# A change to a kernel

A Trainium2 kernel in Tile for eight cores. Each change is traced through the code before it is run; then its result is given, and at the end why.

## The inputs

From the reference program:

~~~python
D_MODEL = 1024
BATCH = 1
SEQ = 1024
DEPTH = 2
HEAD_DIM = 64
D_ATTN = D_MODEL // 2
ATTN_HEADS = D_ATTN // HEAD_DIM
Q_BLOCK = 128
D_CONV = D_MODEL // 4
CONV_K = 3
D_POOL = D_MODEL // 4
POOL_WINDOWS = (2, 4, 8, 16)
POOL_GROUPS = len(POOL_WINDOWS)
POOL_GROUP_DIM = D_POOL // POOL_GROUPS
POOL_OUT_DIM = D_MODEL // POOL_GROUPS
N_BRANCHES = 3
D_FF = -(-8 * D_MODEL // (3 * 256)) * 256
EPS = 1e-6
IN_SIZES = (D_ATTN, D_ATTN, D_ATTN, ATTN_HEADS, D_CONV, D_CONV, D_CONV, D_POOL, N_BRANCHES * D_MODEL)
D_IN = sum(IN_SIZES)
IN_SPLITS = tuple(int(v) for v in np.cumsum(IN_SIZES)[:-1])
kernel_name = "fox_conv_pool_gated_hybrid"
_drawn_inputs = setup_float32
def setup_float32(seed: int = 0) -> dict:
    key = jax.random.key(0)
    ks = jax.random.split(key, 16)
    nrm = lambda k, shape, fan_in: jax.random.normal(k, shape, jnp.float32) * (fan_in ** -0.5)
    return {
        "x": jax.random.normal(ks[0], (BATCH, SEQ, D_MODEL), jnp.float32),
        "norm_mix_g": 1.0 + 0.02 * jax.random.normal(ks[1], (DEPTH, D_MODEL), jnp.float32),
        "w_in": nrm(ks[2], (DEPTH, D_MODEL, D_IN), D_MODEL),
        "forget_b": jax.random.uniform(ks[3], (DEPTH, ATTN_HEADS), jnp.float32, 2.0, 5.0),
        "q_norm_g": 1.0 + 0.02 * jax.random.normal(ks[4], (DEPTH, HEAD_DIM), jnp.float32),
        "k_norm_g": 1.0 + 0.02 * jax.random.normal(ks[5], (DEPTH, HEAD_DIM), jnp.float32),
        "w_attn_out": nrm(ks[6], (DEPTH, D_ATTN, D_MODEL), D_ATTN),
        "conv_w": nrm(ks[7], (DEPTH, CONV_K, D_CONV), CONV_K),
        "w_conv_out": nrm(ks[8], (DEPTH, D_CONV, D_MODEL), D_CONV),
        "pool_w": nrm(ks[9], (DEPTH, POOL_GROUPS, POOL_GROUP_DIM, POOL_OUT_DIM), POOL_GROUP_DIM),
        "pool_scale": 1.0 + 0.1 * jax.random.normal(ks[10], (DEPTH, D_MODEL), jnp.float32),
        "w_o": nrm(ks[11], (DEPTH, D_MODEL, D_MODEL), D_MODEL),
        "norm_ffn_g": 1.0 + 0.02 * jax.random.normal(ks[12], (DEPTH, D_MODEL), jnp.float32),
        "w_ffn_in": nrm(ks[13], (DEPTH, D_MODEL, 2 * D_FF), D_MODEL),
        "w_ffn_out": nrm(ks[14], (DEPTH, D_FF, D_MODEL), D_FF),
    }
def setup_float32(seed=0):
    import zlib
    import numpy as np
    out = dict(_drawn_inputs(seed))
    spreads = {}
    factors = {'q_norm_g': 8.0, 'k_norm_g': 8.0, 'norm_ffn_g': 3.173}
    for name, (base, spread) in spreads.items():
        noise = np.random.default_rng([zlib.crc32(name.encode()), seed]).standard_normal(out[name].shape)
        drawn = base * np.exp(spread * noise) if base else spread * noise
        out[name] = __import__('jax').numpy.asarray(drawn.astype(out[name].dtype))
    for name, factor in factors.items():
        out[name] = (out[name] * factor).astype(out[name].dtype)
    return out
def setup_inputs():
    return {k: jnp.asarray(v).astype(jnp.bfloat16) for k, v in setup_float32(0).items()}
~~~

## The kernel

This version passes the check below. Parts that the changes do not touch are left out, as marked.

~~~python
import numpy as np
import ml_dtypes
from concourse import mybir
import concourse.bass as bass
BF = mybir.dt.bfloat16
F32 = mybir.dt.float32
FH = mybir.dt.float16
I32 = mybir.dt.int32
AF = mybir.ActivationFunctionType
ALU = mybir.AluOpType
AX = mybir.AxisListType
EPS = 1e-6
# ... lines 13 to 19 left out
def _consts():
    i = np.arange(128)
    ident = np.eye(128)
    triu = (i[:, None] <= i[None, :]).astype(np.float64)
# ... lines 24 to 28 left out
    ones = np.ones((128, 128))
    base = np.concatenate([ident, triu, sh1, sh2, co1, co2, mask, ones], axis=1)
    bands = np.zeros((8, 128, 384))
    for core in range(8):
# ... lines 33 to 38 left out
        first = np.where((d >= 0) & (d < w), 1.0 / cnt, 0.0) - ident
        bands[core] = np.concatenate([cur, prev, first], axis=1)
    return base.astype(ml_dtypes.bfloat16), bands.astype(ml_dtypes.bfloat16)
def kernel(tc, ins, outs):
# ... lines 43 to 50 left out
    W = es.enter_context(tc.sbuf_pool(name="w", bufs=1))
    P = es.enter_context(tc.sbuf_pool(name="p", bufs=1))
    PS = es.enter_context(tc.psum_pool(name="ps", bufs=1))
    pid = nc.sync.partition_id()
    dma = nc.sync.dma_start
    last_pe = [None]
    def matmul(*a, **k):
        last_pe[0] = nc.tensor.matmul(*a, **k)
        return last_pe[0]
    def transpose(*a):
        last_pe[0] = nc.tensor.transpose(*a)
        return last_pe[0]
    def bank(name, dt=F32):
        return PS.tile([128, 512 if dt == F32 else 1024], dt, name=name, tag="b", bufs=8)
    pend = deque()
# ... lines 66 to 82 stand in the diff
    cbv = base_d[:, :].rearrange("p (a b) -> p a b", a=8)
    nc.scalar.dma_start(out=CB[:, 0, :], in_=cbv[:, 0, :])
    ident, triu, sh1, sh2, co1, co2, maskn, ones = [CB[:, i, :] for i in range(8)]
    gvec = W.tile([128, 4, 8], BF, name="gvec")
    def load_g(i):
        src = ins["norm_mix_g" if i < 2 else "norm_ffn_g"][i % 2].rearrange("(k p) -> p k", p=128)
        return nc.scalar.dma_start(out=gvec[:, i, :], in_=src)
    load_g(0)
    nc.scalar.dma_start(out=CB[:, 1:8, :], in_=cbv[:, 1:8, :])
    wt = {}
    bands = W.tile([128, 3, 128], BF, name="bands")
    def load_weights(l, which):
# ... lines 95 to 154 stand in the diff
            src = ins["w_ffn_out"][l].rearrange("(r q) d -> r q d", q=352)
# ... lines 156 to 167 stand in the diff
    for c in range(2):
        nc.gpsimd.memset(actp[c][96:128, 2], 0.0)
    Zt = [W.tile([128, 5, 32], BF, name=f"Z{c}") for c in range(2)]
    nc.gpsimd.memset(Zt[0][:, 0, :], 0.0)
    def exchange(dst, src, stream, **pat):
        with tc.collective(replica_groups=GROUPS, shared_outs=[dst], sems=1, stream=stream) as cc:
            (recv,) = cc.sems
            inc = cc.remote_dma_broadcast_einops(dst, src, remote_sem=recv, **pat)
            cc.wait_inc(recv, inc, acquire=[dst])
            return cc.last_trigger
    def allgather(dst, src, stream):
        return exchange(dst, src, stream, repeat="R p f -> S p R f")
    def alltoall(dst, src, stream):
        return exchange(dst, src, stream, rearrange="R p S f -> S p R f")
    hT, NS = {}, {}
    MAGIC = float(0x5F3759DF + 0x40000000 - 0x400000)
# ... lines 184 to 188 left out
        for _ in range(2):
# ... lines 190 to 192 left out
    def gather_h(c, h):
        H = P.tile([128, 8, 512], FH, name="H", tag=f"H{c}")
        trig = allgather(H[:], h[:].rearrange("p k t -> p (k t)"), f"s{c}")
        hT[c] = H[:].rearrange("p r (k t) -> p r k t", k=8)
        return trig
    def update_norm(c, gi, pos, scale):
        x = xT[c]
        sq = P.tile([128, 8, 64], BF, name="sq", tag=f"sq{c}")
        xg = P.tile([128, 8, 64], F32, name="xg", tag=f"xg{c}")
        for hf in range(2):
            hs = slice(4 * hf, 4 * hf + 4)
# ... lines 204 to 210 stand in the diff
        sq, xg = NS[c]
        ps = bank("nps")
        for k in range(8):
            matmul(ps[:, 0:64], ones, sq[:, k, :], start=(k == 0), stop=(k == 7))
        w = P.tile([128, 64], F32, name="nv", tag=f"nv{c}")
        y = P.tile([128, 64], F32, name="ny", tag=f"ny{c}")
        t = P.tile([128, 64], F32, name="nt", tag=f"nt{c}")
        nc.vector.tensor_scalar(out=w[:], in0=ps[:, 0:64], scalar1=-0.5 / 1024, scalar2=-0.5 * EPS,
                                op0=ALU.mult, op1=ALU.add)
        rsqrt_neghalf(w[:], y[:], t[:])
# ... lines 221 to 287 stand in the diff
        cw = wt["cw", l]
# ... lines 289 to 312 stand in the diff
            alltoall(RXg[c][:].rearrange("p r j t -> p r (j t)"), gp[:].rearrange("p r j t -> p r (j t)"), f"s{c}")
    def G_small(c, l):
        T = Tt[c]
        ZJ = Ut[c, "z"]
        smf = wt["smf", l]
# ... lines 318 to 325 stand in the diff
        pt = bank("pqk", FH)
        qn = QN[c]
        for t in range(4):
            transpose(pt[:, t * 128:(t + 1) * 128], qn[:, 2 * t:2 * t + 2, :].rearrange("p a d -> p (a d)"), idh[:])
        nc.scalar.activation(qaug[0:64, sl], pt[0:64, 0:512], AF.Copy)
        nc.vector.tensor_scalar(out=kaug[0:64, sl], in0=pt[64:128, 0:512], scalar1=smf[64:128, 0:1], scalar2=None,
                                op0=ALU.mult)
# ... lines 333 to 413 stand in the diff
    def M_pre(c):
        RP = RXp[c]
# ... lines 416 to 431 stand in the diff
            ycp, ya = bank("ycp"), bank("ya")
            for mm_ in range(4):
                m = hf * 4 + mm_
                o = slice(256 + mm_ * 64, 320 + mm_ * 64)
                matmul(ycp[:, o], wt["p", l][:, m // 2, (m % 2) * 128:(m % 2) * 128 + 128], Dk[:, m // 2, :],
                       start=True, stop=True)
            for mm_ in range(4):
                m = hf * 4 + mm_
                o = slice(mm_ * 64, mm_ * 64 + 64)
                for k in range(2):
                    matmul(ycp[:, o], wt["c", l][:, k, m * 128:(m + 1) * 128], Uk[:, k, :], start=(k == 0), stop=(k == 1))
            for mm_ in range(4):
                m = hf * 4 + mm_
                o = slice(mm_ * 64, mm_ * 64 + 64)
                for k in range(4):
                    matmul(ya[:, o], wt["a", l][:, k, m * 128:(m + 1) * 128], Ak[:, k, :], start=(k == 0), stop=(k == 3))
            hs = slice(4 * hf, 4 * hf + 4)
            ms = [P.tile([128, 4, 64], BF, name=f"m{b}", tag=f"m{b}", bufs=2) for b in range(3)]
            mg = P.tile([128, 4, 64], BF, name="mg", tag=f"mg{c}{hf}")
            srcs = (ya[:, 0:256], ycp[:, 0:256], ycp[:, 256:512])
            for b in (2, 1, 0):
                nc.vector.scalar_tensor_tensor(out=ms[b][:], in0=RG[:, hs, b, :], scalar=1.0,
                                               in1=srcs[b].rearrange("p (m t) -> p m t", m=4), op0=ALU.add, op1=ALU.mult)
                if b == 1:
# ... lines 456 to 462 stand in the diff
        for hf in range(2):
            for m in range(8):
                for k in range(4):
                    matmul(pos[m // 4][:, (m % 4) * 64:(m % 4) * 64 + 64],
                           wt["o", l][:, hf * 4 + k, m * 128:(m + 1) * 128], mgs[hf][:, k, :],
# ... lines 468 to 474 stand in the diff
        H = hT[c]
        n = 128 if j < 2 else 96
        js = slice(j * 128, j * 128 + n)
        if h == 0:
            FB[c] = [bank("pgt")]
# ... lines 480 to 490 stand in the diff
            th = P.tile([128, 512], BF, name="th", tag="th", bufs=2)
            nc.scalar.activation(th[0:n], pg[0:n], AF.Tanh, scale=0.5)
            s = P.tile([128, 512], F32, name="s", tag="s", bufs=2)
            nc.vector.scalar_tensor_tensor(out=s[0:n], in0=th[0:n], scalar=1.0, in1=pg[0:n], op0=ALU.add, op1=ALU.mult)
            nc.vector.scalar_tensor_tensor(out=actp[c][0:n, j, :, :], in0=s[0:n].rearrange("p (s t) -> p s t", s=8),
                                           scalar=0.5, in1=pu[0:n].rearrange("p (s t) -> p s t", s=8),
                                           op0=ALU.mult, op1=ALU.mult)
# ... lines 498 to 507 stand in the diff
                matmul(pfs[m // 4][:, (m % 4) * 64:(m % 4) * 64 + 64], wt["fo", l][0:n, r, j, m * 128:(m + 1) * 128],
# ... lines 509 to 515 stand in the diff
            update_norm(c, 1, pfs, 1.0)
    def final(c, h, pf):
        xb = P.tile([128, 4, 64], BF, name="xb", tag=f"xb{c}{h}")
        nc.vector.tensor_tensor(out=xb[:], in0=pf[:, 0:256].rearrange("p (m t) -> p m t", m=4),
                                in1=xT[c][:, 4 * h:4 * h + 4], op=ALU.add)
        pt = bank("po", BF)
        for k in range(4):
            q = k // 2
            transpose(pt[q * 64:q * 64 + 64, (k % 2) * 128:(k % 2) * 128 + 128], xb[:, k, :], ident)
        fo = P.tile([128, 256], BF, name="fo", tag=f"fo{c}{h}")
        nc.vector.tensor_copy(fo[:], pt[:, 0:256])
        if h == 0:
            FINS[c] = P.tile([128, 2, 8, 256], BF, name="FIN", tag=f"H{c}")
        FIN = FINS[c][:, h]
        allgather(FIN, fo[:], f"s{c}")
        for q in range(2):
            eng = nc.sync if q == 0 else nc.scalar
            f0 = h * 512 + q * 256
            eng.dma_start(out=out[0, c * 512:(c + 1) * 512, f0:f0 + 256].rearrange("(r t) f -> t r f", t=64),
                          in_=FINS[c][q * 64:q * 64 + 64, h])
# ... lines 536 to 554 stand in the diff
    for k in range(8):
        transpose(pt0[:, k * 128:(k + 1) * 128], X0[:, k * 128:(k + 1) * 128], ident)
# ... lines 557 to 654 stand in the diff
~~~

## The check

Each version is built for the chip and then run in the instruction-level simulator with its race detector on. The run must end, and the outputs must be finite and agree with the reference within bounds. A version can fail by a data race, a semaphore race, a deadlock, NaN or inf, wrong values, a read of memory that it has not written, or a refusal by the build. The simulator fills memory that was never written with NaN and refuses most reads of bytes that still belong to an earlier tile. Tile gives a tile its slot at its first write; tiles of one tag take their slots in the order in which the code first writes them, while other ready work may be reordered; a deadlock over slots is found when the kernel is built.

## Change 1, to the kernel above

~~~diff
--- before.py
+++ after.py
@@ -66,17 +66,29 @@
     def after(inst, on):
         tc.add_manual_dep(inst.ins, on.ins.name,
                           mybir.DependencyInfo(mybir.DependencyClass.Sync, mybir.DependencyReason.DATA), reason="pace")
-    def pace(n=1):
-        for _ in range(n):
-            if not pend:
-                return
-            i = pend.popleft()()
+    budget = [0.0]
+    PE_SHARE = 0.6
+    def pace(us):
+        if not pend:
+            budget[0] = 0.0
+            return
+        budget[0] += us * PE_SHARE
+        while pend and budget[0] >= pend[0][0]:
+            cost, fn, _ = pend.popleft()
+            budget[0] -= cost
+            i = fn()
+            if last_pe[0] is not None:
+                after(i, last_pe[0])
+    def need(*key):
+        while any(p[2] == key for p in pend):
+            i = pend.popleft()[1]()
             if last_pe[0] is not None:
                 after(i, last_pe[0])
     def flush():
         while pend:
-            pend.popleft()()
-    X0 = P.tile([128, 1024], BF, name="X0", tag="E", bufs=2)
+            pend.popleft()[1]()
+    XS = P.tile([128, 4096], BF, name="XS", tag="EB")
+    X0 = XS[:, 0:1024]
     for c in range(2):
         dma(out=X0[c * 64:(c + 1) * 64, :], in_=ins["x"][0, bass.ds(pid * 64 + c * 512, 64), :])
     CB = W.tile([128, 8, 128], BF, name="CB")
@@ -95,60 +107,60 @@
         wi = ins["w_in"]
         def cols(off, n):
             return wi[l, :, bass.ds(pid * n + off, n)].rearrange("(k p) f -> p k f", p=128)
-        def q(**kw):
-            pend.append(lambda: dma(**kw))
+        def q(us, **kw):
+            pend.append((us, lambda: dma(**kw), (which, l)))
         if which == "tok":
             t = W.tile([128, 8, 321], BF, name=f"wtok{l}", tag="wtok")
             sm = W.tile([128, 4], BF, name=f"sm{l}", tag="sm")
             cw = W.tile([128, 3, 32], BF, name=f"cw{l}", tag="cw")
             smf = W.tile([128, 2], F32, name=f"smf{l}", tag="smf")
             for j in range(3):
-                q(out=t[:, :, j * 64:(j + 1) * 64], in_=cols(512 * j, 64))
+                q(0.73, out=t[:, :, j * 64:(j + 1) * 64], in_=cols(512 * j, 64))
             for j in range(4):
-                q(out=t[:, :, 192 + 32 * j:224 + 32 * j], in_=cols(1544 + 256 * j, 32))
-            q(out=t[:, :, 320:321], in_=cols(1536, 1))
-            q(out=sm[64:128, 0:1], in_=ins["q_norm_g"][l].rearrange("(p o) -> p o", o=1))
-            q(out=sm[64:128, 1:2], in_=ins["k_norm_g"][l].rearrange("(p o) -> p o", o=1))
-            q(out=sm[:, 2:3], in_=ins["forget_b"][l:l + 1, :].broadcast_to([128, 1]))
+                q(0.45, out=t[:, :, 192 + 32 * j:224 + 32 * j], in_=cols(1544 + 256 * j, 32))
+            q(0.45, out=t[:, :, 320:321], in_=cols(1536, 1))
+            q(0.05, out=sm[64:128, 0:1], in_=ins["q_norm_g"][l].rearrange("(p o) -> p o", o=1))
+            q(0.05, out=sm[64:128, 1:2], in_=ins["k_norm_g"][l].rearrange("(p o) -> p o", o=1))
+            q(0.05, out=sm[:, 2:3], in_=ins["forget_b"][l:l + 1, :].broadcast_to([128, 1]))
             def fin():
                 i = dma(out=cw[:], in_=ins["conv_w"][l:l + 1].broadcast_to([128, 3, 32]))
                 nc.vector.scalar_tensor_tensor(out=smf[64:128, 0:1], in0=sm[64:128, 0:1], scalar=0.125,
                                                in1=sm[64:128, 1:2], op0=ALU.mult, op1=ALU.mult)
                 nc.vector.tensor_copy(smf[:, 1:2], sm[:, 2:3])
                 return i
-            pend.append(fin)
+            pend.append((0.2, fin, (which, l)))
             wt["tok", l], wt["cw", l], wt["smf", l] = t, cw, smf
         elif which == "gate":
             t = W.tile([128, 3, 8, 128], BF, name=f"wg{l}", tag="wg")
             for b in range(3):
-                q(out=t[:, b], in_=cols(2568 + 1024 * b, 128))
+                q(1.5, out=t[:, b], in_=cols(2568 + 1024 * b, 128))
             wt["gate", l] = t
         elif which == "mix":
             pw = W.tile([64, 4, 256], BF, name=f"pw{l}", tag="pw")
-            sc = P.tile([64, 1024], BF, name=f"psc{l}", tag="ET", bufs=2)
+            sc = W.tile([64, 1024], BF, name=f"psc{l}", tag="psc")
             cv = W.tile([128, 2, 1024], BF, name=f"wc{l}", tag="wc")
             a = W.tile([128, 4, 1024], BF, name=f"wa{l}", tag="wa")
             o = W.tile([128, 8, 1024], BF, name=f"wo{l}", tag="wo")
-            q(out=pw[:], in_=ins["pool_w"][l].rearrange("g p f -> p g f"))
+            q(0.4, out=pw[:], in_=ins["pool_w"][l].rearrange("g p f -> p g f"))
             def fin():
                 i = dma(out=sc[:], in_=ins["pool_scale"][l:l + 1, :].broadcast_to([64, 1024]))
                 nc.vector.tensor_tensor(out=pw[:], in0=pw[:], in1=sc[:].rearrange("p (g f) -> p g f", g=4), op=ALU.mult)
                 return i
-            pend.append(fin)
-            q(out=cv[:], in_=ins["w_conv_out"][l].rearrange("(k p) f -> p k f", p=128))
+            pend.append((0.2, fin, (which, l)))
+            q(1.5, out=cv[:], in_=ins["w_conv_out"][l].rearrange("(k p) f -> p k f", p=128))
             wa = ins["w_attn_out"][l].rearrange("(k p) f -> p k f", p=128)
             for k in range(0, 4, 2):
-                q(out=a[:, k:k + 2], in_=wa[:, k:k + 2])
+                q(1.5, out=a[:, k:k + 2], in_=wa[:, k:k + 2])
             wo = ins["w_o"][l].rearrange("(k p) f -> p k f", p=128)
             for k in range(0, 8, 2):
-                q(out=o[:, k:k + 2], in_=wo[:, k:k + 2])
+                q(1.5, out=o[:, k:k + 2], in_=wo[:, k:k + 2])
             wt["a", l], wt["c", l], wt["p", l], wt["o", l] = a, cv, pw, o
         elif which == "fi":
             t = W.tile([128, 8, 2, 352], BF, name=f"wfi{l}", tag="wfi")
             for h in range(2):
                 src = ins["w_ffn_in"][l, :, bass.ds(pid * 352 + 2816 * h, 352)].rearrange("(k p) f -> p k f", p=128)
                 for k in range(0, 8, 4):
-                    q(out=t[:, k:k + 4, h, :], in_=src[:, k:k + 4])
+                    q(1.1, out=t[:, k:k + 4, h, :], in_=src[:, k:k + 4])
             wt["fi", l] = t
         elif which == "fo":
             t = W.tile([128, 8, 3, 1024], BF, name=f"wfo{l}", tag="wfo")
@@ -156,12 +168,18 @@
             for r in range(0, 8, 2):
                 for j in range(3):
                     n = 128 if j < 2 else 96
-                    q(out=t[0:n, r:r + 2, j, :], in_=src[r:r + 2, j * 128:j * 128 + n, :].rearrange("r p d -> p r d"))
+                    q(1.5, out=t[0:n, r:r + 2, j, :], in_=src[r:r + 2, j * 128:j * 128 + n, :].rearrange("r p d -> p r d"))
             wt["fo", l] = t
     xT = [W.tile([128, 8, 64], F32, name=f"xT{c}") for c in range(2)]
-    kaug = W.tile([66, 1024], FH, name="kaug")
-    qaug = W.tile([66, 1024], FH, name="qaug")
+    kaug = W.tile([98, 1024], FH, name="kaug")
+    qaug = W.tile([98, 1024], FH, name="qaug")
+    Tt = [W.tile([128, 4, 256], BF, name=f"T{c}") for c in range(2)]
+    nc.gpsimd.memset(qaug[64:96, :], 0.0)
     nc.gpsimd.memset(qaug[64:66, :], 32.0)
+    nc.gpsimd.memset(kaug[64:96, :], 0.0)
+    nc.gpsimd.memset(kaug[96:98, :], -32.0)
+    for c in range(2):
+        nc.gpsimd.memset(Tt[c][:, :, 0:64], 1.0)
     idh = W.tile([128, 128], FH, name="idh")
     nc.vector.tensor_copy(idh[:], ident)
     actp = [W.tile([128, 3, 8, 64], BF, name=f"actp{c}") for c in range(2)]
@@ -204,7 +222,7 @@
             nc.vector.scalar_tensor_tensor(out=x[:, hs], in0=pos[hf][:, 0:256].rearrange("p (m t) -> p m t", m=4),
                                            scalar=scale, in1=x[:, hs], op0=ALU.mult, op1=ALU.add)
             nc.scalar.activation(sq[:, hs], x[:, hs], AF.Square)
-        nc.vector.tensor_tensor(out=xg[:], in0=x[:], in1=gvec[:, gi, :].unsqueeze(2).broadcast_to([128, 8, 64]),
+        nc.gpsimd.tensor_tensor(out=xg[:], in0=x[:], in1=gvec[:, gi, :].unsqueeze(2).broadcast_to([128, 8, 64]),
                                 op=ALU.mult)
         NS[c] = (sq, xg)
     def norm_rest(c):
@@ -221,67 +239,70 @@
         h = P.tile([128, 8, 64], FH, name="h", tag=f"h{c}")
         nc.vector.tensor_tensor(out=h[:], in0=xg[:], in1=y[:].unsqueeze(1).broadcast_to([128, 8, 64]), op=ALU.mult)
         return gather_h(c, h)
-    Tt, tot, RXg, RXp, Ut, QN = {}, {}, {}, {}, {}, {}
+    RXg, RXp, Ut, QN = {}, {}, {}, {}
     QKt = {}
     def P_tile(c, l, t):
         H = hT[c]
         wtok, smf = wt["tok", l], wt["smf", l]
         if t == 0:
-            Tt[c] = P.tile([128, 4, 192], BF, name=f"T{c}{l}", tag=f"T{c}")
-            QKt[c] = (P.tile([128, 4, 128], F32, name="QK", tag="QK"), P.tile([128, 4], F32, name="zf", tag=f"zf{c}"))
+            QKt[c] = (P.tile([128, 4, 128], F32, name="QK", tag=f"QK{c}"), P.tile([128, 4], F32, name="zf", tag=f"zf{c}"),
+                      P.tile([128, 8], F32, name="ssq", tag=f"ssq{c}"))
         T = Tt[c]
-        QK, zf = QKt[c]
-        if True:
-            ps = bank("ptok")
-            for k in range(8):
-                for hf in range(2):
-                    matmul(ps[hf * 64:hf * 64 + 64, 0:321], H[:, 2 * t + hf, k, :], wtok[:, k, :],
-                           start=(k == 0), stop=(k == 7))
-            nc.scalar.activation(T[:, t, :], ps[:, 128:320], AF.Copy)
-            nc.vector.tensor_copy(QK[:, t, :], ps[:, 0:128])
-            nc.vector.tensor_scalar(out=zf[:, t:t + 1], in0=ps[:, 320:321], scalar1=smf[:, 1:2], scalar2=None, op0=ALU.add)
-            pace()
-        if t == 3:
-            P_post(c)
-    def P_post(c):
-        QK, zf = QKt[c]
-        sq = P.tile([128, 8, 64], F32, name="qksq", tag="qksq")
+        QK, zf, ssq = QKt[c]
+        need("tok", l)
+        ps = bank("ptok")
+        for k in range(8):
+            for hf in range(2):
+                matmul(ps[hf * 64:hf * 64 + 64, 0:321], H[:, 2 * t + hf, k, :], wtok[:, k, :],
+                       start=(k == 0), stop=(k == 7))
+        jk = P.tile([128, 64], BF, name="jk", tag="jk", bufs=2)
+        for a in range(2):
+            nc.scalar.activation(jk[:], ps[:, a * 64:a * 64 + 64], AF.Square, accum_out=ssq[:, 2 * t + a:2 * t + a + 1])
+        nc.vector.tensor_scalar(out=zf[:, t:t + 1], in0=ps[:, 320:321], scalar1=smf[:, 1:2], scalar2=None, op0=ALU.add)
+        nc.vector.tensor_copy(QK[:, t, :], ps[:, 0:128])
+        nc.scalar.activation(T[:, t, 64:256], ps[:, 128:320], AF.Copy)
+        pace(1.43)
+    def P_post(c, l):
+        QK, zf, ssq = QKt[c]
         qk = QK[:].rearrange("p t (a d) -> p t a d", a=2)
-        nc.vector.tensor_tensor(out=sq[:].rearrange("p (t a) d -> p t a d", a=2), in0=qk, in1=qk, op=ALU.mult)
-        cmb = P.tile([128, 12], F32, name="cmb", tag=f"cmb{c}")
-        nc.vector.reduce_sum(cmb[:, 0:8], sq[:], axis=AX.X)
-        nc.vector.tensor_scalar(out=cmb[:, 0:8], in0=cmb[:, 0:8], scalar1=1.0 / 64, scalar2=EPS, op0=ALU.mult, op1=ALU.add)
-        az = P.tile([128, 8], F32, name="az", tag=f"az{c}")
-        nc.scalar.activation(az[:, 0:4], zf[:], AF.Abs)
-        nc.scalar.activation(az[:, 0:4], az[:, 0:4], AF.Exp, scale=-1.0)
-        nc.vector.tensor_scalar(out=cmb[:, 8:12], in0=az[:, 0:4], scalar1=1.0, scalar2=None, op0=ALU.add)
-        nc.vector.tensor_scalar(out=az[:, 4:8], in0=zf[:], scalar1=-1.0, scalar2=0.0, op0=ALU.mult, op1=ALU.max)
-        lg = P.tile([128, 12], F32, name="lg", tag=f"lg{c}")
-        nc.scalar.activation(lg[:], cmb[:], AF.Ln)
-        rq = P.tile([128, 8], F32, name="rq", tag=f"rq{c}")
-        nc.scalar.activation(rq[:], lg[:, 0:8], AF.Exp, scale=-0.5)
+        V = nc.vector
+        az = P.tile([128, 8, 4], F32, name="az", tag=f"az{c}")
+        rq = P.tile([128, 3, 8], F32, name="rq", tag=f"rq{c}")
+        hl = P.tile([128, 2, 4], BF, name="hl", tag=f"hl{c}")
+        y, t = rq[:, 1, :], rq[:, 2, :]
+        V.scalar_tensor_tensor(out=az[:, 0, :], in0=zf[:], scalar=-1.0, in1=zf[:], op0=ALU.mult, op1=ALU.max)
+        V.tensor_scalar(out=rq[:, 0, :], in0=ssq[:], scalar1=-0.5 / 64, scalar2=-0.5 * EPS, op0=ALU.mult, op1=ALU.add)
+        w = rq[:, 0, :]
+        e, u, y0, E, a, b, g = [az[:, i, :] for i in range(1, 8)]
+        nc.scalar.activation(e, az[:, 0, :], AF.Exp, scale=-1.0)
+        V.tensor_scalar(out=y.bitcast(I32), in0=w.bitcast(I32), scalar1=1, scalar2=None, op0=ALU.logical_shift_right)
+        V.tensor_scalar(out=g, in0=zf[:], scalar1=-1.0, scalar2=0.0, op0=ALU.mult, op1=ALU.max)
+        V.tensor_scalar(out=y.bitcast(I32), in0=y.bitcast(I32), scalar1=-1.0, scalar2=MAGIC, op0=ALU.mult, op1=ALU.add)
+        V.tensor_scalar(out=u, in0=e, scalar1=-0.307, scalar2=1.0, op0=ALU.mult, op1=ALU.add)
+        V.tensor_tensor(out=t, in0=y, in1=y, op=ALU.mult)
+        V.tensor_tensor(out=y0, in0=u, in1=e, op=ALU.mult)
+        V.tensor_tensor(out=t, in0=t, in1=w, op=ALU.mult)
+        nc.scalar.activation(E, y0, AF.Exp)
+        V.scalar_tensor_tensor(out=y, in0=t, scalar=1.5, in1=y, op0=ALU.add, op1=ALU.mult)
+        V.tensor_tensor(out=t, in0=y, in1=y, op=ALU.mult)
+        V.scalar_tensor_tensor(out=b, in0=e, scalar=1.0, in1=E, op0=ALU.add, op1=ALU.add)
+        V.scalar_tensor_tensor(out=a, in0=e, scalar=1.0, in1=E, op0=ALU.add, op1=ALU.subtract)
+        V.tensor_tensor(out=t, in0=t, in1=w, op=ALU.mult)
+        V.reciprocal(b, b)
+        V.scalar_tensor_tensor(out=y, in0=t, scalar=1.5, in1=y, op0=ALU.add, op1=ALU.mult)
+        V.tensor_tensor(out=a, in0=a, in1=b, op=ALU.mult)
+        V.tensor_tensor(out=y0, in0=y0, in1=g, op=ALU.add)
         qn = P.tile([128, 8, 64], FH, name="qn", tag=f"qn{c}")
-        nc.vector.tensor_tensor(out=qn[:].rearrange("p (t a) d -> p t a d", a=2), in0=qk,
-                                in1=rq[:].rearrange("p (t a) -> p t a", a=2).unsqueeze(3).broadcast_to([128, 4, 2, 64]),
-                                op=ALU.mult)
+        V.tensor_tensor(out=qn[:].rearrange("p (t a) d -> p t a d", a=2), in0=qk,
+                        in1=y.rearrange("p (t a) -> p t a", a=2).unsqueeze(3).broadcast_to([128, 4, 2, 64]),
+                        op=ALU.mult)
+        V.scalar_tensor_tensor(out=y0, in0=a, scalar=2.0, in1=y0, op0=ALU.mult, op1=ALU.add)
+        V.tensor_copy(hl[:, 0, :], y0)
+        V.tensor_tensor(out=hl[:, 1, :], in0=y0, in1=hl[:, 0, :], op=ALU.subtract)
         QN[c] = qn
-        pre = P.tile([128, 5], F32, name="pre", tag=f"pre{c}")
-        nl = P.tile([128, 4], F32, name="nl", tag=f"nl{c}")
-        nc.vector.tensor_tensor(out=nl[:], in0=lg[:, 8:12], in1=az[:, 4:8], op=ALU.add)
-        if c == 0:
-            nc.vector.memset(pre[:, 0:1], 0.0)
-        else:
-            nc.vector.tensor_copy(pre[:, 0:1], tot[0][:, 4:5])
-        for t in range(4):
-            nc.vector.tensor_tensor(out=pre[:, t + 1:t + 2], in0=pre[:, t:t + 1], in1=nl[:, t:t + 1], op=ALU.add)
-        tot[c] = pre
-        hl = P.tile([128, 4, 4], BF, name="hl", tag=f"hl{c}")
-        nc.vector.tensor_copy(hl[:, 0, :], nl[:])
-        nc.vector.tensor_tensor(out=hl[:, 1, :], in0=nl[:], in1=hl[:, 0, :], op=ALU.subtract)
-        nc.vector.tensor_copy(hl[:, 2, :], pre[:, 0:4])
-        nc.vector.tensor_tensor(out=hl[:, 3, :], in0=pre[:, 0:4], in1=hl[:, 2, :], op=ALU.subtract)
         cc = P.tile([128, 4, 2], FH, name="cc", tag=f"cc{c}")
         Ut[c, "c"] = (hl, cc)
+        G_conv(c, l)
     GP = {}
     def G_conv(c, l):
         T = Tt[c]
@@ -289,24 +310,24 @@
         Z = Zt[c]
         if c == 1:
             nc.gpsimd.tensor_copy(Z[:, 0, :], Zt[0][:, 4, :])
-        nc.vector.tensor_tensor(out=Z[:, 1:5, :], in0=T[:, :, 64:96], in1=T[:, :, 128:160], op=ALU.mult)
+        nc.gpsimd.tensor_tensor(out=Z[:, 1:5, :], in0=T[:, :, 128:160], in1=T[:, :, 192:224], op=ALU.mult)
         ZJ = P.tile([128, 3, 5, 32], BF, name="ZJ", tag=f"ZJ{c}")
         for j in range(3):
-            nc.vector.tensor_tensor(out=ZJ[:, j], in0=Z[:], in1=cw[:, j, :].unsqueeze(1).broadcast_to([128, 5, 32]),
+            nc.gpsimd.tensor_tensor(out=ZJ[:, j], in0=Z[:], in1=cw[:, j, :].unsqueeze(1).broadcast_to([128, 5, 32]),
                                     op=ALU.mult)
         Ut[c, "z"] = ZJ
     def gate(c, l, b):
         H = hT[c]
         if b == 0:
-            G_conv(c, l)
             GP[c] = P.tile([128, 8, 3, 64], BF, name="gp", tag=f"gp{c}")
         gp = GP[c]
         if True:
+            need("gate", l)
             ps = bank("pg")
             for k in range(8):
                 matmul(ps[:], wt["gate", l][:, b, k, :], H[:, :, k, :], start=(k == 0), stop=(k == 7))
                 if k == 4:
-                    pace()
+                    pace(2.1)
             nc.scalar.activation(gp[:, :, b, :], ps[:].rearrange("p (s t) -> p s t", s=8), AF.Tanh, scale=0.5)
         if b == 2:
             RXg[c] = P.tile([128, 8, 3, 64], BF, name="RXg", tag=f"RX{c}")
@@ -318,8 +339,17 @@
         sl = slice(c * 512, (c + 1) * 512)
         hl, cc = Ut[c, "c"]
         pc = bank("pc")
-        for i, m in enumerate((triu, triu, ones, ones)):
-            matmul(pc[:, 0:4], m, hl[:, i, :], start=(i == 0), stop=(i == 3))
+        terms = [(pc[:, 0:4], triu, hl[:, i, :]) for i in range(2)]
+        for t in range(3):
+            for i in range(2):
+                terms.append((pc[:, t + 1:4], ones, hl[:, i, t:t + 1].broadcast_to([128, 3 - t])))
+        if c == 1:
+            hla = Ut[0, "c"][0]
+            for t in range(4):
+                for i in range(2):
+                    terms.append((pc[:, 0:4], ones, hla[:, i, t:t + 1].broadcast_to([128, 4])))
+        for i, (o, m, r_) in enumerate(terms):
+            matmul(o, m, r_, start=(i == 0), stop=(i == len(terms) - 1))
         nc.vector.tensor_scalar(out=cc[:, :, 0], in0=pc[:, 0:4], scalar1=1.0 / 32, scalar2=None, op0=ALU.mult)
         nc.vector.scalar_tensor_tensor(out=cc[:, :, 1], in0=pc[:, 0:4], scalar=1.0 / 32, in1=cc[:, :, 0],
                                        op0=ALU.mult, op1=ALU.subtract)
@@ -333,81 +363,90 @@
         pr = bank("pr")
         for t in range(4):
             matmul(pr[64:66, t * 128:(t + 1) * 128], cc[:, t, :], idh[:], start=True, stop=True)
-        nc.vector.tensor_copy(kaug[64:66, sl], pr[64:66, :])
+        nc.scalar.activation(kaug[64:66, sl], pr[64:66, :], AF.Copy)
         pz = bank("pz")
         terms = [(ident, 2, 1), (sh1, 1, 1), (co1, 1, 0), (sh2, 0, 1), (co2, 0, 0)]
         for i, (m, j, o) in enumerate(terms):
             matmul(pz[:, 0:128], m, ZJ[:, j, o:o + 4, :].rearrange("p t d -> p (t d)"), start=(i == 0), stop=(i == 4))
         U = P.tile([128, 4, 32], BF, name="U", tag=f"U{c}")
-        nc.vector.tensor_tensor(out=U[:], in0=pz[:, 0:128].rearrange("p (t d) -> p t d", t=4), in1=T[:, :, 96:128],
+        nc.vector.tensor_tensor(out=U[:], in0=pz[:, 0:128].rearrange("p (t d) -> p t d", t=4), in1=T[:, :, 160:192],
                                 op=ALU.mult)
         Ut[c] = U
-    TS, PP = {}, {}
+    TS, PP, MX, PAY = {}, {}, {}, {}
     def T_S(c, t):
-        if True:
+        np_ = c + 1
+        if t == 0:
+            MX[c] = P.tile([128, 4, 2], F32, name="mx", tag=f"mx{c}")
+        mx = MX[c]
+        g = c * 4 + t
+        for i in range(np_):
+            n = (t + 1) * 128 if i == c else 512
+            S = bank("S")
+            last = i == c
+            matmul(S[:, 0:n], qaug[0:66, g * 128:(g + 1) * 128], kaug[0:66, 512 * i:512 * i + n], start=True, stop=not last)
+            if last:
+                matmul(S[:, n - 128:n], ident, maskn, start=False, stop=True)
+            nc.vector.reduce_max(mx[:, t, i:i + 1], S[:, 0:n], axis=AX.X)
+        if t < 3:
+            return
+        if c == 1:
+            nc.vector.tensor_tensor(out=mx[:, :, 0], in0=mx[:, :, 0], in1=mx[:, :, 1], op=ALU.max)
+        mh = P.tile([128, 4, 2], FH, name="mh", tag=f"mh{c}")
+        nc.vector.tensor_scalar(out=mh[:, :, 0], in0=mx[:, :, 0], scalar1=1.0 / 32, scalar2=None, op0=ALU.mult)
+        nc.vector.scalar_tensor_tensor(out=mh[:, :, 1], in0=mx[:, :, 0], scalar=1.0 / 32, in1=mh[:, :, 0],
+                                       op0=ALU.mult, op1=ALU.subtract)
+        MX[c] = mh
+    def T_mT(c):
+        mh = MX[c]
+        sl = slice(c * 512, (c + 1) * 512)
+        pm = bank("pm")
+        for t in range(4):
+            matmul(pm[96:98, t * 128:(t + 1) * 128], mh[:, t, :], idh[:], start=True, stop=True)
+        nc.scalar.activation(qaug[96:98, sl], pm[96:98, :], AF.Copy)
+    def T_ST(c, blocks):
+        if blocks[0] == 0:
+            TS[c] = P.tile([128, 8, 512], FH, name="EB", tag="EB")
+        EB = TS[c]
+        for b in blocks:
+            q0 = max(0, b - 4 * c) * 128
+            S = bank("ST")
+            diag = b >= 4 * c
+            matmul(S[:, q0:512], kaug[:, b * 128:(b + 1) * 128], qaug[:, c * 512 + q0:c * 512 + 512],
+                   start=True, stop=not diag)
+            if diag:
+                matmul(S[:, q0:q0 + 128], maskn, ident, start=False, stop=True)
+            nc.scalar.activation(EB[:, b, q0:512], S[:, q0:512], AF.Exp)
+    def T_side(c):
+        T, U = Tt[c], Ut[c]
+        pp = bank("pside")
+        for t in range(4):
             g = c * 4 + t
-            L = (g + 1) * 128
-            np_ = 1 if L <= 512 else 2
-            mx = P.tile([128, 2], F32, name="mx", tag="mx", bufs=4)
-            E = P.tile([128, 1024], FH, name="E", tag="E", bufs=2)
-            sm = P.tile([128, 2], F32, name="sume", tag="sume", bufs=4)
-            Ss = []
-            for i in range(np_):
-                n = min(512, L - 512 * i)
-                S = bank("S")
-                Ss.append((S, n))
-                last = i == np_ - 1
-                matmul(S[:, 0:n], qaug[:, g * 128:(g + 1) * 128], kaug[:, 512 * i:512 * i + n], start=True, stop=not last)
-                if last:
-                    matmul(S[:, n - 128:n], ident, maskn, start=False, stop=True)
-                nc.vector.reduce_max(mx[:, i:i + 1], S[:, 0:n], axis=AX.X, negate=True)
-            if np_ == 2:
-                nc.vector.tensor_tensor(out=mx[:, 0:1], in0=mx[:, 0:1], in1=mx[:, 1:2], op=ALU.min)
-            for i, (S, n) in enumerate(Ss):
-                nc.scalar.activation(E[:, 512 * i:512 * i + n], S[:, 0:n], AF.Exp, bias=mx[:, 0:1], accum_out=sm[:, i:i + 1])
-            if np_ == 2:
-                nc.vector.tensor_tensor(out=sm[:, 0:1], in0=sm[:, 0:1], in1=sm[:, 1:2], op=ALU.add)
-            nc.vector.reciprocal(sm[:, 0:1], sm[:, 0:1])
-            nc.vector.tensor_scalar(out=E[:, 0:L], in0=E[:, 0:L], scalar1=sm[:, 0:1], scalar2=None, op0=ALU.mult)
-            TS[c, t] = E
-    def T_tr(c, t):
-        if True:
-            g = c * 4 + t
-            L = (g + 1) * 128
-            E = TS[c, t]
-            pt = bank("pt", FH)
-            for b in range(g + 1):
-                transpose(pt[:, b * 128:(b + 1) * 128], E[:, b * 128:(b + 1) * 128], idh[:])
-            ET = P.tile([128, 1024], FH, name="ET", tag="ET", bufs=2)
-            TS[c, t] = ET
-            if (c, t) in ((0, 0), (0, 1), (0, 2), (0, 3)):
-                nc.vector.tensor_copy(ET[:, 0:L], pt[:, 0:L])
+            ts = slice(t * 128, (t + 1) * 128)
+            matmul(pp[0:32, ts], U[:, t, :], ident, start=True, stop=True)
+            if g == 0:
+                matmul(pp[32:64, ts], T[:, 0, 224:256], bands[:, 2, :], start=True, stop=True)
             else:
-                nc.scalar.activation(ET[:, 0:L], pt[:, 0:L], AF.Copy)
-    def T_pv(c, t):
-        T, U = Tt[c], Ut[c]
-        if t == 0:
+                pv = Tt[(g - 1) // 4][:, (g - 1) % 4, 224:256]
+                matmul(pp[32:64, ts], T[:, t, 224:256], bands[:, 0, :], start=True, stop=False)
+                matmul(pp[32:64, ts], pv, bands[:, 1, :], start=False, stop=True)
+        PAY[c] = P.tile([128, 8, 64], BF, name="pa", tag=f"pa{c}")
+        nc.scalar.activation(PAY[c][0:64], pp[0:64].rearrange("p (s t) -> p s t", s=8), AF.Copy)
+    def T_pv(c, blocks):
+        nb = 4 * c + 4
+        if blocks[0] == 0:
             PP[c] = bank("ppay")
         pp = PP[c]
-        if True:
-            g = c * 4 + t
-            ET = TS[c, t]
-            ts = slice(t * 128, (t + 1) * 128)
-            for b in range(g + 1):
-                matmul(pp[0:64, ts], Tt[b // 4][:, b % 4, 0:64], ET[:, b * 128:(b + 1) * 128],
-                       start=(b == 0), stop=(b == g))
-            matmul(pp[64:96, ts], U[:, t, :], ident, start=True, stop=True)
-            if g == 0:
-                matmul(pp[96:128, ts], T[:, 0, 160:192], bands[:, 2, :], start=True, stop=True)
-            else:
-                pv = Tt[(g - 1) // 4][:, (g - 1) % 4, 160:192]
-                matmul(pp[96:128, ts], T[:, t, 160:192], bands[:, 0, :], start=True, stop=False)
-                matmul(pp[96:128, ts], pv, bands[:, 1, :], start=False, stop=True)
-            pace()
-        if t < 3:
+        EB = TS[c]
+        for b in blocks:
+            q0 = max(0, b - 4 * c) * 128
+            matmul(pp[:, q0:512], Tt[b // 4][:, b % 4, 0:128], EB[:, b, q0:512], start=(b == 0), stop=(b == nb - 1))
+        if blocks[-1] != nb - 1:
             return
-        pa = P.tile([128, 8, 64], BF, name="pa", tag=f"pa{c}")
-        nc.vector.tensor_copy(pa[:], pp[:].rearrange("p (s t) -> p s t", s=8))
+        pa = PAY[c]
+        rc = P.tile([128, 512], F32, name="rc", tag="s", bufs=2)
+        nc.vector.reciprocal(rc[64:128, :], pp[0:64, :])
+        nc.vector.tensor_tensor(out=pa[64:128], in0=pp[64:128, :].rearrange("p (s t) -> p s t", s=8),
+                                in1=rc[64:128, :].rearrange("p (s t) -> p s t", s=8), op=ALU.mult)
         RXp[c] = P.tile([128, 8, 64], BF, name="RXp", tag=f"RXp{c}")
         alltoall(RXp[c][:], pa[:], f"s{c}")
     MS = {}
@@ -416,16 +455,17 @@
         Ak = P.tile([128, 4, 64], BF, name="Ak", tag=f"Ak{c}")
         Uk = P.tile([128, 2, 64], BF, name="Uk", tag=f"Uk{c}")
         Dk = P.tile([64, 4, 64], BF, name="Dk", tag=f"Dk{c}")
-        nc.vector.tensor_copy(Dk[0:32], RP[96:128, 0::2, :])
-        nc.vector.tensor_copy(Dk[32:64], RP[96:128, 1::2, :])
+        nc.vector.tensor_copy(Dk[0:32], RP[32:64, 0::2, :])
+        nc.vector.tensor_copy(Dk[32:64], RP[32:64, 1::2, :])
         for r in range(4):
-            nc.scalar.activation(Uk[32 * r:32 * r + 32], RP[64:96, r::4, :], AF.Copy)
-        nc.vector.tensor_copy(Ak[0:64], RP[0:64, 0::2, :])
-        nc.vector.tensor_copy(Ak[64:128], RP[0:64, 1::2, :])
+            nc.scalar.activation(Uk[32 * r:32 * r + 32], RP[0:32, r::4, :], AF.Copy)
+        nc.vector.tensor_copy(Ak[0:64], RP[64:128, 0::2, :])
+        nc.vector.tensor_copy(Ak[64:128], RP[64:128, 1::2, :])
         MS[c] = (Ak, Uk, Dk, [])
     def M_y(c, l, hf):
         if hf == 0:
             M_pre(c)
+        need("mix", l)
         Ak, Uk, Dk, mgs = MS[c]
         RG = RXg[c]
         if True:
@@ -456,7 +496,7 @@
                     nc.vector.tensor_tensor(out=ms[2][:], in0=ms[2][:], in1=ms[1][:], op=ALU.add)
             nc.vector.tensor_tensor(out=mg[:], in0=ms[0][:], in1=ms[2][:], op=ALU.add)
             mgs.append(mg)
-            pace()
+            pace(0.93)
     def M_o(c, l):
         mgs = MS[c][3]
         pos = [bank("po0"), bank("po1")]
@@ -468,7 +508,7 @@
                            start=(hf == 0 and k == 0 and m % 4 == 0),
                            stop=(hf == 1 and k == 3 and m % 4 == 3))
         update_norm(c, 2 + l, pos, 0.5)
-        pace()
+        pace(2.1)
     RF, FINS = {}, {}
     FB = {}
     def F_half(c, l, j, h):
@@ -480,11 +520,12 @@
         else:
             FB[c].append(bank("pup"))
         ps = FB[c][h]
+        need("fi", l)
         if True:
             if True:
                 for k in range(8):
                     matmul(ps[0:n, :], wt["fi", l][:, k, h, js], H[:, :, k, :], start=(k == 0), stop=(k == 7))
-                pace()
+                pace(2.1)
             if h == 0:
                 return
             pg, pu = FB[c]
@@ -498,10 +539,11 @@
         RF[c, j] = P.tile([128, 8, 64], BF, name="RF", tag=f"RF{c}{j}")
         alltoall(RF[c, j][:], actp[c][:, j], f"s{c}")
     OB = {}
-    def O_part(c, l, j):
+    def O_part(c, l, j, mid=None):
         if j == 0:
             OB[c] = [bank("pf0"), bank("pf1")]
         pfs = OB[c]
+        need("fo", l)
         n = 128 if j < 2 else 96
         for m in range(8):
             for r in range(8):
@@ -509,7 +551,9 @@
                        RF[c, j][0:n, r, :], start=(j == 0 and r == 0 and m % 4 == 0),
                        stop=(j == 2 and r == 7 and m % 4 == 3))
             if m % 2:
-                pace()
+                pace(0.52)
+            if m == 3 and mid is not None:
+                mid()
             if j == 2 and l == 1 and m % 4 == 3:
                 final(c, m // 4, pfs[m // 4])
         if j == 2 and l == 0:
@@ -536,19 +580,19 @@
     load_weights(0, "tok")
     flush()
     ss = P.tile([128, 4], F32, name="ss", tag="ss")
-    junk = P.tile([128, 1024], BF, name="junk", tag="ET", bufs=2)
-    nc.scalar.activation(junk[:], X0[:], AF.Square, accum_out=ss[:, 0:1])
+    nc.scalar.activation(XS[:, 1024:2048], X0, AF.Square, accum_out=ss[:, 0:1])
     nc.vector.tensor_scalar(out=ss[:, 1:2], in0=ss[:, 0:1], scalar1=-0.5 / 1024, scalar2=-0.5 * EPS, op0=ALU.mult, op1=ALU.add)
     rsqrt_neghalf(ss[:, 1:2], ss[:, 2:3], ss[:, 3:4])
-    XN = P.tile([128, 1024], FH, name="XN", tag="E", bufs=2)
-    nc.vector.tensor_scalar(out=XN[:], in0=X0[:], scalar1=ss[:, 2:3], scalar2=None, op0=ALU.mult)
-    ptn = bank("ptn", FH)
-    for k in range(8):
-        transpose(ptn[:, k * 128:(k + 1) * 128], XN[:, k * 128:(k + 1) * 128], idh[:])
+    dg = P.tile([128, 128], FH, name="dg", tag="dg")
+    nc.vector.tensor_scalar(out=dg[:], in0=ident, scalar1=ss[:, 2:3], scalar2=None, op0=ALU.mult)
     trig = None
     for c in range(2):
+        r_ = slice(c * 64, c * 64 + 64)
+        ptn = bank(f"ptn{c}")
+        for k in range(8):
+            matmul(ptn[:, k * 64:(k + 1) * 64], X0[r_, k * 128:(k + 1) * 128], dg[r_, r_], start=True, stop=True)
         h = P.tile([128, 8, 64], FH, name="h", tag=f"h{c}")
-        nc.vector.tensor_tensor(out=h[:], in0=ptn[:].rearrange("p (k t) -> p k t", k=8)[:, :, c * 64:(c + 1) * 64],
+        nc.vector.tensor_tensor(out=h[:], in0=ptn[:].rearrange("p (k t) -> p k t", k=8),
                                 in1=gvec[:, 0, :].unsqueeze(2).broadcast_to([128, 8, 64]), op=ALU.mult)
         trig = gather_h(c, h)
     pt0 = bank("px0", BF)
@@ -557,98 +601,139 @@
     for c in range(2):
         nc.scalar.activation(xT[c][:], pt0[:].rearrange("p (k t) -> p k t", k=8)[:, :, c * 64:(c + 1) * 64], AF.Copy)
     load_weights(0, "gate")
-    first = pend.popleft()()
+    first = pend.popleft()[1]()
     after(first, trig)
     for _ in range(2):
-        pend.popleft()()
+        pend.popleft()[1]()
     dma(out=bands[:], in_=bands_d[bass.ds(pid, 1), :, :].rearrange("o p (a b) -> p (o a) b", a=3))
     for i in range(1, 4):
         src = ins["norm_mix_g" if i < 2 else "norm_ffn_g"][i % 2].rearrange("(k p) -> p k", p=128)
         dma(out=gvec[:, i, :], in_=src)
     load_weights(0, "mix")
     load_weights(0, "fi")
+    load_weights(0, "fo")
     A, B = 0, 1
-    def P_all(c, l):
-        for t in range(4):
-            P_tile(c, l, t)
     sched = tc.manual_schedule(engines={mybir.EngineType.PE})
     sched.__enter__()
-    P_all(A, 0)
+    for t in range(4):
+        P_tile(A, 0, t)
+    P_post(A, 0)
     for l in range(2):
-        gate(A, l, 0)
-        if l == 1:
-            norm_rest(B)
-        gate(A, l, 1)
-        G_small(A, l)
-        gate(A, l, 2)
-        for t in range(4):
-            T_S(A, t)
-        P_tile(B, l, 0)
-        T_tr(A, 0)
-        T_tr(A, 1)
-        P_tile(B, l, 1)
-        T_pv(A, 0)
-        T_pv(A, 1)
-        T_tr(A, 2)
-        P_tile(B, l, 2)
-        T_pv(A, 2)
-        T_tr(A, 3)
-        P_tile(B, l, 3)
-        T_pv(A, 3)
-        flush()
-        load_weights(l, "fo")
-        gate(B, l, 0)
-        gate(B, l, 1)
-        M_y(A, l, 0)
-        M_y(A, l, 1)
-        G_small(B, l)
-        T_S(B, 0)
-        M_o(A, l)
-        T_S(B, 1)
-        gate(B, l, 2)
-        norm_rest(A)
-        T_tr(B, 0)
-        T_S(B, 2)
-        T_pv(B, 0)
-        T_tr(B, 1)
-        T_S(B, 3)
-        T_pv(B, 1)
-        T_tr(B, 2)
-        T_pv(B, 2)
-        T_tr(B, 3)
-        T_pv(B, 3)
-        F_half(A, l, 0, 0)
-        F_half(A, l, 0, 1)
-        M_y(B, l, 0)
-        M_y(B, l, 1)
-        F_half(A, l, 1, 0)
-        F_half(A, l, 1, 1)
-        M_o(B, l)
-        F_half(A, l, 2, 0)
-        norm_rest(B)
-        F_half(A, l, 2, 1)
-        flush()
         if l == 0:
+            gate(A, l, 0)
+            P_tile(B, l, 0)
+            G_small(A, l)
+            P_tile(B, l, 1)
+            for t in range(4):
+                T_S(A, t)
+            P_tile(B, l, 2)
+            T_mT(A)
+            T_side(A)
+            P_tile(B, l, 3)
+            T_ST(A, range(4))
+            gate(A, l, 1)
+            T_pv(A, range(4))
+            P_post(B, l)
+            gate(A, l, 2)
+            gate(B, l, 0)
+            G_small(B, l)
+            M_y(A, l, 0)
+            M_y(A, l, 1)
+            T_S(B, 0)
+            T_S(B, 1)
+            gate(B, l, 1)
+            M_o(A, l)
+            T_S(B, 2)
+            T_S(B, 3)
+            T_side(B)
+            norm_rest(A)
+            gate(B, l, 2)
             load_weights(1, "tok")
             load_weights(1, "gate")
-        O_part(A, l, 0)
-        O_part(A, l, 1)
-        O_part(A, l, 2)
-        F_half(B, l, 0, 0)
-        if l == 0:
+            T_mT(B)
+            T_ST(B, range(4))
+            T_ST(B, range(4, 8))
+            T_pv(B, range(4))
+            T_pv(B, range(4, 8))
+            F_half(A, l, 0, 0)
+            F_half(A, l, 0, 1)
+            F_half(A, l, 1, 0)
+            M_y(B, l, 0)
+            M_y(B, l, 1)
+            F_half(A, l, 1, 1)
+            M_o(B, l)
+            load_weights(1, "mix")
+            F_half(A, l, 2, 0)
+            norm_rest(B)
+            F_half(A, l, 2, 1)
+            O_part(A, l, 0)
+            O_part(A, l, 1)
+            F_half(B, l, 0, 0)
+            O_part(A, l, 2)
+            F_half(B, l, 0, 1)
             norm_rest(A)
-        F_half(B, l, 0, 1)
-        F_half(B, l, 1, 0)
-        F_half(B, l, 1, 1)
-        F_half(B, l, 2, 0)
-        F_half(B, l, 2, 1)
-        flush()
-        if l == 0:
-            load_weights(1, "mix")
+            F_half(B, l, 1, 0)
+            F_half(B, l, 1, 1)
+            F_half(B, l, 2, 0)
+            F_half(B, l, 2, 1)
             load_weights(1, "fi")
-            P_all(A, 1)
-        O_part(B, l, 0)
-        O_part(B, l, 1)
-        O_part(B, l, 2)
+            for t in range(4):
+                P_tile(A, 1, t)
+            P_post(A, 1)
+        else:
+            O_part(B, 0, 0)
+            G_small(A, l)
+            O_part(B, 0, 1)
+            for t in range(4):
+                T_S(A, t)
+            O_part(B, 0, 2)
+            load_weights(1, "fo")
+            T_mT(A)
+            T_side(A)
+            gate(A, l, 0)
+            norm_rest(B)
+            T_ST(A, range(4))
+            gate(A, l, 1)
+            T_pv(A, range(4))
+            gate(A, l, 2)
+            for t in range(4):
+                P_tile(B, l, t)
+            P_post(B, l)
+            M_y(A, l, 0)
+            M_y(A, l, 1)
+            gate(B, l, 0)
+            M_o(A, l)
+            G_small(B, l)
+            gate(B, l, 1)
+            norm_rest(A)
+            T_S(B, 0)
+            T_S(B, 1)
+            gate(B, l, 2)
+            T_S(B, 2)
+            T_S(B, 3)
+            T_side(B)
+            F_half(A, l, 0, 0)
+            T_mT(B)
+            F_half(A, l, 0, 1)
+            T_ST(B, range(4))
+            F_half(A, l, 1, 0)
+            T_ST(B, range(4, 8))
+            T_pv(B, range(4))
+            F_half(A, l, 1, 1)
+            T_pv(B, range(4, 8))
+            F_half(A, l, 2, 0)
+            F_half(A, l, 2, 1)
+            M_y(B, l, 0)
+            M_y(B, l, 1)
+            O_part(A, l, 0)
+            M_o(B, l)
+            O_part(A, l, 1, mid=lambda: norm_rest(B))
+            O_part(A, l, 2)
+            for j in range(3):
+                F_half(B, l, j, 0)
+                F_half(B, l, j, 1)
+            O_part(B, l, 0)
+            O_part(B, l, 1)
+            O_part(B, l, 2)
     sched.__exit__(None, None, None)
     es.close()
~~~

### Trace

1. The diff hunk by hunk.
- `pace(us)`, `need`, `flush`: `pend` entries become (cost, fn, key). `XS` (tag "EB") replaces X0 in tag "E".
- `load_weights`: costs and keys; `psc` moves to W.
- Constants: `kaug`/`qaug` grow to 98 rows, with zeroed gaps and rows 96:98; `Tt` becomes two W tiles with 64 columns of ones.
- `xg` and the conv products go to gpsimd.
- `P_tile`/`P_post`: `ssq` by `accum_out`, bit-trick rsqrt, softplus without Ln, `hl` of two rows.
- `G_small`: carry sums in bank `pc`; T columns +64.
- Attention: `T_S`, `T_mT`, `T_ST`, `T_side`, `T_pv`; tags mx, mh, EB, pa, "s"; `M_pre` rows permuted.
- Prologue: `dg` matmuls into two `ptn` banks. Main loop: new PE order.

2. Can `need` miss or over-pop? `need("tok", l)` makes key `("tok", l)`, and `q` stores `(which, l)`: these match. It pops from the left, so "mix",1 drains tok,1 and gate,1 first. All three prologue `popleft()[1]()` calls use index 1. Weights of every kind are drained before first use: tok in P_tile, gate in gate, mix in M_y (M_o follows), fi in F_half, fo in O_part.

3. Do weight reloads meet live readers? `load_weights(1,"tok")` and "gate" come after `gate(B,0,2)`; `P_tile(B,0,3)` and `G_small(B,0)` are earlier. "mix",1 follows `M_o(B,0)`; "fi",1 follows `F_half(B,0,2,1)`; "fo",1 follows `O_part(B,0,2)`. No DMA waits for a reader that stands behind it.

4. Does SBUF hold it? W, padded to 32 B: wtok 5152, sm/cw/smf 256, wg 6144, pw 2048, psc 2048, wc 4096, wa 8192, wo 16384, wfi 11264, wfo 49152, xT 4096, kaug+qaug 4096, T 4096, idh 256, actp 6144, Z 640, CB 2048, gvec 64, bands 768: 126944.
P: EB 8192, H 16384, sq 2048, xg 4096, nv/ny/nt 1536, h 2048, QK 4096, gp 6144, RX 6144, RXp 2048, m 3072, mg 2048, th 2048, s 4096, RF 6144, Ak/Uk/Dk 2560, pa 2048, xb 2048, fo 2048, qn 2048, U 512, ZJ 1920, small ones (az, rq, hl, cc, ssq, zf, mx, mh, ss, jk, dg) 1376: 84704.
The sum is 211648. The Trainium skill's SBUF page gives about 208 KiB usable, 212992. It fits with about 1,200 bytes spare, provided the left-out lines 43 to 50 allocate nothing.

5. Prologue. `X0[r_, k*128:...]` is [64,128] and `dg[r_, r_]` is [64,64], both starting at partition 0 or 64. The output is x transposed times the row scale, [128,64]; eight of them fill 512 fp32, one bank. The two row positions write different banks. X0 readers end before EB's first write.

6. rsqrt in `P_post`. w = -0.5(mean+eps); its sign bit shifts to 0x40000000 and the halving costs 0x400000, and MAGIC cancels both. Two steps t=y·y, t·w, (t+1.5)·y follow. `ssq` index 2t+a matches `y.rearrange("p (t a)")`. All eight columns are written by t=3.

7. Softplus: |z| from max(-z,z); e=exp(-|z|); y0=e(1-0.307e); E=exp(y0); a=1+e-E, b=1+e+E. The result is y0+max(-z,0)+2a/b, a Halley step for ln(1+e). The list unpacks seven names from az rows 1 to 7; E reads y0 before g is added.

8. Cumulative sum. `triu` with start covers `pc[:,0:4]`; t=0 adds its total to columns 1:4, t=1 to 2:4, t=2 to 3:4. For c=1, `Ut[0,"c"][0]` adds all four totals of A. Is that A's same layer? `G_small(B,0)` precedes `P_post(A,1)`, and `G_small(B,1)` follows it: yes.

9. Columns and rows. T[64:256]=ps[128:320], so v is 64:128 and the old slices 64:96, 96:128, 128:160, 160:192 become 128:160, 160:192, 192:224, 224:256, as used. Payload rows: conv 0:32, pool 32:64, attention 64:128; `M_pre` reads exactly those.

10. Augmented rows. Who writes qaug and kaug 64:98? qaug 64:66=32, 66:96=0, 96:98 from `T_mT`; kaug 64:66 from `pr`, 66:96=0, 96:98=-32. `T_S` takes 0:66 only. In `T_ST` the product adds -32·(m/32) in two fp16 parts, so the exponent peaks near zero. `maskn` as stationary against `ident` gives its transpose, which the [k,q] block needs.

11. `T_ST`/`T_pv` trips. A, b=0: q0=0; b=3: q0=384, diagonal. B, b=2: q0=0, no mask; b=4: q0=0, diagonal; b=7: q0=384. `T_pv` reads the same columns of EB, and b=0 with start covers all 512, so no unwritten byte is read. The second B call has blocks[0]=4, so neither EB nor `ppay` is replaced. pp[0:64] are denominators from the ones, pp[64:128] numerators. The divide takes pp from PSUM and rc from SBUF: one PSUM input.

12. `T_side`: pp[0:32] and pp[32:64] are different quadrants, so one `start` cannot clear the other's bits; within pool each t finishes before the next starts. For B, t=0, pv is `Tt[0][:,3]`, still layer l since `P_tile(A,1)` comes after `T_side(B)` and `T_pv(B)`.

13. Gpsimd operands: T, Z, cw, xT, gvec are all SBUF. Zt[0][:,4] is copied by `P_post(B,0)` before `P_post(A,1)` rewrites it.

14. Can PSUM slots close a cycle? The longest holder is pf0/pf1 of `O_part(B,0,*)`, across G_small(A)'s four banks and four S banks. Tile takes slots from a free pool, and those others are released by ACT or DVE reads needing no later PE work, so two held banks leave six cycling. A pgt held across `M_y(B)` leaves seven. `ppay` beside pgt and pup leaves five. No cycle.

15. H slots: each `norm_rest(c)` follows the last gate, P_tile or F_half read of the former H. In layer 1, `norm_rest(B)` runs inside `O_part(A,1,1)` after `M_o(B)`, before `F_half(B)`. M_y follows gate b=2 and `T_pv` for each c, so RXg and RXp are set.

16. Weighing. No fault was followed to a failure. The tightest point is the SBUF total of step 4, which closes by about 1,200 bytes; next is the held pf0/pf1. The riskiest new access is the 98-row read in `T_ST`, closed by the memsets of qaug[64:96], kaug[64:96] and kaug[96:98] with `T_mT`'s write to qaug[96:98]. The forecast is a pass.

Verdict before the run: it passes the check (chance of passing: 80 in 100).

### Result

The version passed the check.

## Why change 1 passed

A near version read memory that it had not written, or went out of bounds:

~~~text
concourse.bass_interp.WorkerFailure: Worker process crashed during simulation: 2 (exit code 1), 3 (exit code 1), 4 (exit code 1), 5 (exit code 1)
Worker 2 raised RuntimeError: Attempt to read data for sbuf tensor wfo0_225 (id: 38) accessed memory that's uninitialized
(The other workers' errors are in this exception's `raised`, and on stderr.)
~~~

From that version to this one:

~~~diff
--- before.py
+++ after.py
@@ -75,7 +75,12 @@
         budget[0] += us * PE_SHARE
         while pend and budget[0] >= pend[0][0]:
-            cost, fn = pend.popleft()
+            cost, fn, _ = pend.popleft()
             budget[0] -= cost
             i = fn()
+            if last_pe[0] is not None:
+                after(i, last_pe[0])
+    def need(*key):
+        while any(p[2] == key for p in pend):
+            i = pend.popleft()[1]()
             if last_pe[0] is not None:
                 after(i, last_pe[0])
@@ -104,5 +109,5 @@
             return wi[l, :, bass.ds(pid * n + off, n)].rearrange("(k p) f -> p k f", p=128)
         def q(us, **kw):
-            pend.append((us, lambda: dma(**kw)))
+            pend.append((us, lambda: dma(**kw), (which, l)))
         if which == "tok":
             t = W.tile([128, 8, 321], BF, name=f"wtok{l}", tag="wtok")
@@ -124,5 +129,5 @@
                 nc.vector.tensor_copy(smf[:, 1:2], sm[:, 2:3])
                 return i
-            pend.append((0.2, fin))
+            pend.append((0.2, fin, (which, l)))
             wt["tok", l], wt["cw", l], wt["smf", l] = t, cw, smf
         elif which == "gate":
@@ -142,5 +147,5 @@
                 nc.vector.tensor_tensor(out=pw[:], in0=pw[:], in1=sc[:].rearrange("p (g f) -> p g f", g=4), op=ALU.mult)
                 return i
-            pend.append((0.2, fin))
+            pend.append((0.2, fin, (which, l)))
             q(1.5, out=cv[:], in_=ins["w_conv_out"][l].rearrange("(k p) f -> p k f", p=128))
             wa = ins["w_attn_out"][l].rearrange("(k p) f -> p k f", p=128)
@@ -245,4 +250,5 @@
         T = Tt[c]
         QK, zf, ssq = QKt[c]
+        need("tok", l)
         ps = bank("ptok")
         for k in range(8):
@@ -317,4 +323,5 @@
         gp = GP[c]
         if True:
+            need("gate", l)
             ps = bank("pg")
             for k in range(8):
@@ -459,4 +466,5 @@
         if hf == 0:
             M_pre(c)
+        need("mix", l)
         Ak, Uk, Dk, mgs = MS[c]
         RG = RXg[c]
@@ -513,4 +521,5 @@
             FB[c].append(bank("pup"))
         ps = FB[c][h]
+        need("fi", l)
         if True:
             if True:
@@ -535,4 +544,5 @@
             OB[c] = [bank("pf0"), bank("pf1")]
         pfs = OB[c]
+        need("fo", l)
         n = 128 if j < 2 else 96
         for m in range(8):
@@ -716,5 +726,4 @@
             M_y(B, l, 0)
             M_y(B, l, 1)
-            flush()
             O_part(A, l, 0)
             M_o(B, l)
~~~

The riskiest place is the weight queue. DMAs sit in `pend` as closures, so a matmul traced before its closure is popped reads unwritten bytes, and Tile has no earlier write to order it after.

`O_part` now runs `need("fo", l)` first. It pops while any entry has that key, and `q` stores `(which, l)`.

For layer 0's `fo` pieces the near version had only `pace` ahead of `O_part(A, 0, 0)`. By the code's own costs, when `O_part(A, 0, 0)` is traced the queue needs mix 11.1, fi 4.4 and fo 18, or 33.5. The pacing calls before it total 44.56, times `PE_SHARE` 0.6, or 26.7. That pops mix, fi and seven of the twelve `fo` pieces. The j=0 piece for r=6 and 7 is not among them, yet the first m loop reads r=6.

The message fits: uninitialized data in `wfo0`, layer 0's tile. The reader is likely that matmul, since the message names none. The near version's one `flush()` there stood ahead of layer 1's `O_part`, so layer 0 had nothing. The kernel before the change had `flush()` before `O_part(A, l, 0)` in both layers.

The deciding rule, that a read of unwritten memory is refused, comes from the stated check and the message.

On a chip. No chip run of this version is shown, and a pass in the simulator leaves that open.

The trace in hindsight. The forecast was right. Step 2 decided it: key `("tok", l)` matches the stored `(which, l)`, and "fo" is drained in `O_part` before first use. It did not count what pacing alone would leave behind, which is five of twelve `fo` pieces at `O_part(A, 0, 0)`. The SBUF total recounts to 126944 + 84704 = 211648, about 1,200 below the usable space of about 208 KiB. Step 4 was conditional on left-out lines 43 to 50, and the pass settles that the build found space. It also settles, for the build, the bank-cycle doubt of step 14. Step 16 named the 98-row read as riskiest, while the near run failed at the queue.

To carry over. When a flush of deferred weight loads is replaced by budgeted popping, compare the queued cost with the credit granted before each first reader, and look for a call that drains that exact key before the matmul is traced.
